# A change to a kernel

A Trainium2 kernel in raw Bass. Each change is traced through the code before it is run; then its result is given, and at the end why.

## The inputs

From the reference program:

~~~python
D_MODEL = 1024
BATCH = 1
SEQ = 512
DEPTH = 2
DEC_BATCH = 1
DEC_SEQ = 256
PAST_LEN = 128
HEAD_DIM = 64
N_ATT_HEADS = 8
N_KV_HEADS = 2
ATT_WIDTH = N_ATT_HEADS * HEAD_DIM
KV_WIDTH = N_KV_HEADS * HEAD_DIM
WINDOW = 128
BLOCK = 128
ROT_DIM = HEAD_DIM // 4
ROPE_THETA = 500000.0
MLSTM_WIDTH = D_MODEL - ATT_WIDTH
N_MLSTM_HEADS = 4
MLSTM_HEAD_DIM = MLSTM_WIDTH // N_MLSTM_HEADS
CHUNK = 128
CONV_WIDTH = 3
MIX_WIDTH = ATT_WIDTH + MLSTM_WIDTH
OFF_AQ = 0
OFF_AK = OFF_AQ + ATT_WIDTH
OFF_AV = OFF_AK + KV_WIDTH
OFF_MQ = OFF_AV + KV_WIDTH
OFF_MK = OFF_MQ + MLSTM_WIDTH
OFF_MV = OFF_MK + MLSTM_WIDTH
OFF_MO = OFF_MV + MLSTM_WIDTH
OFF_G = OFF_MO + MLSTM_WIDTH
N_GATE_COLS = 4 * N_MLSTM_HEADS
IN_WIDTH = OFF_G + N_GATE_COLS
N_MEM = 256
N_X_HEADS = 4
X_HEAD_DIM = D_MODEL // N_X_HEADS
N_EXPERTS = 16
N_GROUPS = 4
EXPERTS_PER_GROUP = N_EXPERTS // N_GROUPS
TOP_K = 2
D_FF_EXPERT = 512
MOE_BLOCK = 128
ALPHA = (2.0 * DEPTH) ** 0.25
BETA = (8.0 * DEPTH) ** -0.25
~~~

The reference program's inputs, by name, type and shape:

~~~text
x_prompt: float32 [1, 512, 1024]
x_sample: float32 [1, 256, 1024]
mem_prompt: float32 [1, 256, 1024]
mem_sample: float32 [1, 256, 1024]
w_in: float32 [2, 1024, 2832]
gate_bias: float32 [2, 16]
conv_w: float32 [2, 3, 1024]
conv_b: float32 [2, 1024]
attn_sink: float32 [2, 8]
attn_norm_g: float32 [2, 512]
mlstm_norm_g: float32 [2, 512]
w_out: float32 [2, 1024, 1024]
ln1_g: float32 [2, 1024]
ln1_b: float32 [2, 1024]
wq_mem: float32 [2, 1024, 1024]
wkv_mem: float32 [2, 1024, 2048]
wo_mem: float32 [2, 1024, 1024]
ln2_g: float32 [2, 1024]
ln2_b: float32 [2, 1024]
router_w: float32 [1024, 16]
router_bias: float32 [16]
w_gate: float32 [2, 16, 1024, 512]
w_up: float32 [2, 16, 1024, 512]
w_down: float32 [2, 16, 512, 1024]
ln3_g: float32 [2, 1024]
ln3_b: float32 [2, 1024]
~~~

## The kernel

This version passes the check below. Parts that the changes do not touch are left out, as marked.

~~~python
from contextlib import ExitStack
import numpy as np
import concourse.bass as bass
from concourse import mybir
F32 = mybir.dt.float32
F32R = mybir.dt.float32r
I32 = mybir.dt.int32
U32 = mybir.dt.uint32
ALU = mybir.AluOpType
ACT = mybir.ActivationFunctionType
AX = mybir.AxisListType
P = 128
DEPTH = 2
D = 1024
KD = D // P
SEQS = (512, 256)
T = sum(SEQS)
NC = T // P
# ... lines 19 to 38 left out
NE = 16
# ... lines 40 to 42 left out
BLOCKS = (2 * T - NE) // P + NE
XBLOCKS = BLOCKS + 2
EXPERT_ROWS = T
EXPERT_BLOCKS = EXPERT_ROWS // P
ID_COLS = 16
ALPHA = (2.0 * DEPTH) ** 0.25
NEG = -1e30
SLOTS = 3
# ... lines 51 to 112 left out
ROUTER_ORDER = ([("wx", 4, 0), ("wx", 4, 1)] + [("x3", c, h) for c in range(4) for h in range(2)] + [("rl", 0), ("wx", 5, 0),
                ("x3", 4, 0), ("x3", 4, 1), ("rl", 1), ("rk", 0), ("wx", 5, 1), ("rk", 1), ("x3", 5, 0), ("x3", 5, 1),
# ... lines 115 to 121 left out
def tile_plan():
# ... lines 123 to 133 left out
    for k in ("gi", "gf", "gs", "kt0", "kt1"):
# ... lines 135 to 174 left out
    for j in range(KD):
        for s in range(2):
            add(("qx", j, s), every)
    add(("sx", 0), (0, 1, 2))
    add(("sx", 1), (0, 1, 2))
    for i in range(12):
# ... lines 181 to 183 left out
        if i % 4 == 3:
            for m in range(4):
                add(("ox", i // 4, m), (3, 4))
            if i // 4:
                for c in (2 * (i // 4) - 2, 2 * (i // 4) - 1):
                    for h in range(2):
                        add(("wx", c, h), (5, 6, 7))
    for key in ROUTER_ORDER:
        add(key, {"wx": (5, 6, 7), "x3": (0, 1, 2), "rl": (4,), "rk": (3,)}[key[0]])
# ... lines 193 to 198 left out
UNITS = [
# ... lines 200 to 202 left out
    ("wv1", ("vm", 3, 1)), ("wq0", ("qx", 3, 1)), ("wq1", ("qx", KD - 1, 1)),
    ("wx0", ("wx", NC - 1, 1)), ("wx1", ("wx", NC - 1, 1)),
]
UNIT = {name: n for n, (name, _) in enumerate(UNITS)}
AHEAD = SLOTS
assert DEPTH == 2 and [name for name, _ in UNITS[:AHEAD]] == ["kvg", "q", "mk"]
def build_program(nc, x_prompt, x_sample, mem_prompt, mem_sample, w_in, gate_bias, conv_w, conv_b, attn_sink,
                  attn_norm_g, mlstm_norm_g, w_out, ln1_g, ln1_b, wq_mem, wkv_mem, wo_mem, ln2_g, ln2_b,
                  router_w, router_bias, w_gate, w_up, w_down, ln3_g, ln3_b, consts, y_prompt, y_sample,
                  stop_after=None):
    x_rows = nc.dram_tensor("x_rows", [T, D], F32).ap()
    slot_tokens = nc.dram_tensor("slot_tokens", [NE * EXPERT_ROWS, ID_COLS], F32).ap()
    slots_y = nc.dram_tensor("slots_y", [BLOCKS * P, D], F32).ap()
    with ExitStack() as ctx:
# ... lines 217 to 222 left out
        def lsem(name):
            s = sem(name)
            layer_sems.append(s)
            return s
# ... lines 227 to 235 left out
        ring = sb("weight_slots", SLOTS * 4096)
        y_t, y_parts = sb_both("mixed", NC * D)
        y = y_t[:, :].rearrange("p (c d) -> p c d", c=NC)
        qx = y_t[:, :].rearrange("p (k t) -> p k t", k=KD)
# ... lines 240 to 254 left out
        block_tokens = sb("block_tokens", ID_COLS)
# ... lines 256 to 259 left out
        def unit_view(name, cols, k=KD):
            s = UNIT[name] % SLOTS
            return ring[:, s * 4096:s * 4096 + k * cols].rearrange("p (k n) -> p k n", k=k)
# ... lines 263 to 305 left out
        NS_ = NC * NE
# ... lines 307 to 310 left out
        r_nb, r_end, r_start, r_slot = rt(NE), rt(NE), rt(NE), rt(NS_)
        r_cmp, r_cmp2 = rt(XBLOCKS * NE), rt(XBLOCKS * NE)
        r_be, r_bei, r_first, r_row = rt(XBLOCKS), rt(XBLOCKS, I32), rt(XBLOCKS), rt(XBLOCKS, I32)
        r_nbi = rt(1, I32)
# ... lines 315 to 322 left out
        x_in = [sem(f"x_loaded{i}") for i in range(3)]
# ... lines 324 to 345 left out
        s_masked = lsem("scores_masked")
        m_ready = lsem("row_max_ready")
        p_ready = lsem("probs_ready")
        cv_exp = lsem("conv_exp_ready")
        cv_used = lsem("conv_exp_used")
        o_exp = lsem("o_exp_ready")
        att_rs = lsem("attention_rms_ready")
        y_att = lsem("attention_half_ready")
        d_exp = lsem("decay_ready")
        d_masked = lsem("decay_masked")
        sw_ready = lsem("weights_ready")
        h_rs = lsem("h_rms_ready")
        y_ml = lsem("mlstm_half_ready")
        ln_var = lsem("ln_variance_ready")
        ln_rstd = lsem("ln_rstd_ready")
        x_ready = lsem("x_ready")
        xm_ready = lsem("cross_max_ready")
        xe_ready = lsem("cross_exp_ready")
        xp_ready = lsem("cross_probs_ready")
        sig_ready = lsem("router_exp_ready")
        mask_ready = lsem("expert_mask_ready")
        ids_loaded = lsem("block_tokens_loaded")
        tokens_loaded = lsem("token_numbers_loaded")
        slots_ready = lsem("slots_ready")
        ids_ready = lsem("block_experts_ready")
        y_ids_ready = lsem("output_slots_ready")
# ... lines 372 to 378 stand in the diff
        d_loaded = lsem("down_weights_loaded")
        xT_filled = lsem("block_xT_filled")
        xT_ready = lsem("block_xT_ready")
        g_filled = lsem("block_gate_filled")
        g_ready = lsem("block_silu_ready")
        u_filled = lsem("block_up_filled")
        ul_filled = lsem("block_up_left_filled")
        hl_done = lsem("block_h_left_ready")
        h_done = lsem("block_h_ready")
        hTl_filled = lsem("block_hT_left_filled")
        hTl_ready = lsem("block_hT_left_ready")
        hT_filled = lsem("block_hT_filled")
        hT_ready = lsem("block_hT_ready")
        y_filled = lsem("block_y_filled")
        yl_ready = lsem("block_y_left_ready")
        yr_ready = lsem("block_y_right_ready")
        y_stored = lsem("block_y_stored")
        all_stored = lsem("all_blocks_stored")
        mem_hi = lsem("memory_high_part_ready")
        w_hi = lsem("weights_high_part_ready")
        w_lo = lsem("weights_low_part_ready")
        ln_gained = lsem("layer_output_times_gain")
        ln_scaled = lsem("layer_output_scaled")
        x_out = lsem("layer_output_ready")
        def tile_filled(eng, key):
            b, use = TILES[key]
            eng.wait_ge(filled[b], use + 1)
# ... lines 406 to 421 left out
        def load_ahead(sp, layer):
# ... lines 423 to 426 left out
            for n, off in ((1, 0), (2, OFF_MK)):
                v = unit_view(UNITS[n][0], 512)
# ... lines 429 to 470 left out
        with nc.Fori(0, DEPTH) as l:
            with nc.Block() as block:
                @block.sync
                def _(sp):
                    def load_unit(name, last, n):
                        s = n % SLOTS
                        tile_filled(sp, UNITS[n - SLOTS][1])
                        if name == "mem":
                            v = ring[:, s * 4096:(s + 1) * 4096].rearrange("p (m d) -> p m d", m=2 * MC)
                            sp.dma_start(v[:, 0:MC, :], mem_prompt[0].rearrange("(m p) d -> p m d", p=P)).then_inc(unit_loaded[s], 16)
                            sp.dma_start(v[:, MC:2 * MC, :], mem_sample[0].rearrange("(m p) d -> p m d", p=P)).then_inc(unit_loaded[s], 16)
                            return
                        w, off = {"mq": (w_in, OFF_MQ), "mv": (w_in, OFF_MV),
                                  "mo": (w_in, OFF_MO), "wo0": (w_out, 0), "wo1": (w_out, 512), "wk0": (wkv_mem, 0),
                                  "wk1": (wkv_mem, 512), "wv0": (wkv_mem, 1024), "wv1": (wkv_mem, 1536),
                                  "wq0": (wq_mem, 0), "wq1": (wq_mem, 512), "wx0": (wo_mem, 0), "wx1": (wo_mem, 512)}[name]
                        src = w[l].rearrange("(k p) n -> p k n", p=P)[:, :, off:off + 512]
                        v = unit_view(name, 512)
                        for h in range(2):
                            sp.dma_start(v[:, 4 * h:4 * h + 4, :], src[:, 4 * h:4 * h + 4, :]).then_inc(unit_loaded[s], 16)
                    for n, (name, last) in enumerate(UNITS[AHEAD:], AHEAD):
                        load_unit(name, last, n)
                        if n == AHEAD + 1:
                            sp.wait_ge(zeros_made, 1)
                            with sp.If(l < 1):
                                each = NE * EXPERT_ROWS * ID_COLS // (P * 512)
                                sp.dma_start(slot_tokens.rearrange("(p r) n -> p (r n)", p=P).rearrange("p (b n) -> p b n", b=each),
                                             zero_rows.unsqueeze(1).broadcast_to([P, each, 512])).then_inc(zeros_stored, 16)
                                for h in range(2):
                                    sp.dma_start(slots_y.rearrange("(b p) d -> p b d", p=P)[:, :, 512 * h:512 * h + 512],
# ... lines 501 to 533 stand in the diff
                        sp.wait_ge(u_filled, n_blocks + 1)
                        sp.wait_ge(y_filled, 2 * n_blocks + 1)
                        load_ahead(sp, nc.s_assert_within(l + 1, 1, DEPTH - 1, skip_runtime_bounds_check_because="only before the last layer"))
                    with sp.If(l > DEPTH - 2):
                        for c in range(NC):
                            out = (y_prompt, y_sample)[SEQ_OF[c]]
                            sp.wait_ge(x_out, c + 1)
                            sp.dma_start(out[0].rearrange("(c p) d -> c p d", p=P)[c - BASE[SEQ_OF[c]]], x[:, c, :]).then_inc(out_stored, 16)
                @block.gpsimd
                def _(pool):
                    nc.gpsimd.memset(va[:, :, :, MD:MD + 1], 1.0).then_inc(ones_made, 1)
                    m = 0
                    for g, (h, s) in enumerate(ML_GROUPS):
                        for sc in range(CHUNKS[s]):
                            for d in range(2):
                                pool.wait_ge(d_exp, m + 1)
                                diag = dec[:, m // 2 % 2, d, 0:P] if d == 0 else dec[:, m // 2 % 2, d, sc * P:(sc + 1) * P]
                                sign = 1 if d == 0 else -1
                                nc.gpsimd.affine_select(out=diag, in_=diag, compare_op=ALU.is_ge, fill=0.0, base=0,
                                                        pattern=[[sign, P]], channel_multiplier=-sign).then_inc(d_masked, 1)
                                m += 1
                    pool.wait_ge(zeros_stored, 48)
                    pool.wait_ge(tokens_loaded, 16)
                    for g, (c0, n) in enumerate(ROUTER_PARTS):
                        pool.wait_ge(slots_ready, g + 1)
                        for c in range(c0, c0 + n):
                            for a in range(2):
                                nc.gpsimd.indirect_dma_start(
# ... lines 562 to 580 stand in the diff
                    pool.wait_ge(all_stored, 1)
                    for c in range(NC):
                        for a in range(2):
                            nc.gpsimd.indirect_dma_start(
                                gath[:, a, c, :], None, slots_y[:, :],
                                bass.IndirectOffsetOnAxis(ap=y_ids[:, a * NC + c:a * NC + c + 1].bitcast(U32), axis=0)).then_inc(gathered[c], 16)
                    pool.wait_ge(ln_rows_loaded[2], 32)
                    for c in range(NC):
                        pool.wait_ge(ln_scaled, c + 1)
                        nc.gpsimd.tensor_tensor(x[:, c, :], x[:, c, :], lnb, ALU.add).then_inc(x_out, 1)
# ... lines 591 to 597 stand in the diff
                    steps = [0]
                    def step(ins):
                        steps[0] += 1
                        ins.then_inc(act_done, 1)
                        act.wait_ge(act_done, steps[0])
                    signals = {}
                    def own(sem_):
                        signals[sem_.name] = signals.get(sem_.name, 0) + 1
                        act.wait_ge(sem_, signals[sem_.name])
                    def rstd(out, var, n, scale, eps):
                        step(nc.scalar.activation(out, var, ACT.Ln, bias=eps, scale=scale))
                        return nc.scalar.activation(out, out, ACT.Exp, scale=-0.5)
                    def drain_copy(key, out, cols, parts=P):
                        tile_filled(act, key)
                        nc.scalar.activation(out, bank_of(key)[0:parts, 0:cols], ACT.Copy).then_inc(drain_sem(key), 1)
                        tile_drained(act, key)
                    act.preload_act_table_set("natural_log_exp_and_others")
                    for dst, src in ((gbias[:, :], gate_bias), (sink[:, :], attn_sink), (gmix[:, 0:ATT], attn_norm_g),
                                     (gmix[:, ATT:D], mlstm_norm_g)):
                        act.dma_start(dst, src[l].partition_broadcast(P)).then_inc(rows_loaded, 16)
                    act.dma_start(z[0:24, 0:P], conv_w[l].rearrange("t (j p) -> (t j) p", p=P)).then_inc(taps_loaded, 16)
                    act.dma_start(z[24:32, 0:P], conv_b[l].rearrange("(j p) -> j p", p=P)).then_inc(taps_loaded, 16)
                    for c in range(NC):
                        tile_filled(act, ("q", c))
                        nc.scalar.activation(y[:, c, 0:ATT].rearrange("p (j t d) -> p t j d", j=GRP, t=NKV),
                                             bank_of(("q", c))[:, :].rearrange("p (t j d) -> p t j d", j=GRP, t=NKV),
                                             ACT.Copy).then_inc(drain_sem(("q", c)), 1)
# ... lines 625 to 627 left out
                    tile_filled(act, ("gs",))
                    step(nc.scalar.activation(rows[:, 0, 512:T], bank_of(("gs",))[0:8, 0:256], ACT.Copy))
                    nc.scalar.activation(rows[:, 1, 512:T], bank_of(("gs",))[0:8, 256:512], ACT.Copy).then_inc(drain_sem(("gs",)), 1)
                    tile_drained(act, ("gs",))
                    tile_drained(act, ("gf",))
                    tile_drained(act, ("gs",))
# ... lines 634 to 637 left out
                    for c in range(NC):
                        key = ("qt", c)
                        tile_filled(act, key)
# ... lines 641 to 646 left out
                    def stream_tile(key):
# ... lines 648 to 656 left out
                        elif key[0] == "v":
                            tile_filled(act, key)
# ... lines 659 to 661 left out
                        else:
                            tile_filled(act, key)
# ... lines 664 to 671 left out
                    for i in range(13):
                        w = slot_tiles(i)
                        if i:
                            n = keys_of(GROUP_ORDER[i - 1][0])[1] * P
                            for j in range(GRP):
                                key = ("pt", i - 1, j)
                                tile_filled(act, key)
# ... lines 679 to 695 left out
                    def drain_turned(key, c, h):
                        tile_filled(act, key)
# ... lines 698 to 701 left out
                    for g in range(10):
                        if g < 8:
                            h, s = ML_GROUPS[g]
                            n = CHUNKS[s]
                            for d in range(2):
                                key = ("rb", g, d)
                                tile_filled(act, key)
# ... lines 709 to 754 left out
                    for k in range(KD):
                        key = ("mt", k)
                        tile_filled(act, key)
# ... lines 758 to 763 left out
                    def split_quarter(q):
# ... lines 765 to 767 left out
                        tile_filled(act, ("wo", NC - 1, 1) if q == 1 else QUARTERS[q - 2][1] if q > 1 else ("mt", KD - 1))
# ... lines 769 to 773 left out
                    for q in range(8):
                        for key in QUARTERS[q]:
                            if key[0] == "km":
                                drain_copy(key, km[:, key[1], :], 512)
                            else:
                                tile_filled(act, key)
# ... lines 780 to 789 left out
                    for j in range(KD):
                        for s in range(2):
                            lo = BASE[s] * P
                            drain_copy(("qx", j, s), qx[:, j, lo:lo + SEQS[s]], SEQS[s])
                    def cross_tail(cp):
                        for m in range(0, 4, 2):
                            key = ("ox", cp, m)
                            tile_filled(act, key)
# ... lines 798 to 804 left out
                    for i in range(12):
                        act.wait_ge(xm_ready, i + 1)
                        key = ("sx", i)
                        if i >= 2:
                            tile_filled(act, ("px", i - 2))
# ... lines 810 to 819 left out
                        if i:
                            c, hp = X_ITEMS[i - 1]
                            key = ("px", i - 1)
                            tile_filled(act, key)
                            if (i - 1) % 4 == 0 and i > 1:
                                tile_filled(act, ("ox", (i - 1) // 4 - 1, 3))
                            nc.scalar.activation(xpt[:, 2 * hp:2 * hp + 2, :, (c % 2) * P:(c % 2 + 1) * P],
                                                 bank_of(key)[:, :].rearrange("p (h m t) -> p h m t", h=2, m=MC),
                                                 ACT.Copy).then_inc(drain_sem(key), 1)
                            tile_drained(act, key)
                        if i and (i - 1) % 4 == 3:
                            cross_tail((i - 1) // 4)
                    c, hp = X_ITEMS[11]
                    key = ("px", 11)
                    tile_filled(act, key)
                    nc.scalar.activation(xpt[:, 2 * hp:2 * hp + 2, :, P:2 * P],
                                         bank_of(key)[:, :].rearrange("p (h m t) -> p h m t", h=2, m=MC),
                                         ACT.Copy).then_inc(drain_sem(key), 1)
                    tile_drained(act, key)
                    cross_tail(2)
                    for key in ROUTER_ORDER:
                        if key[0] == "wx" and key[2] == 1:
                            ln_scale(xl + key[1])
                        elif key[0] == "x3":
                            drain_turned(key, key[1], key[2])
                        elif key[0] == "rl":
                            c0, n = ROUTER_PARTS[key[1]]
                            tile_filled(act, key)
                            nc.scalar.activation(r_s[:, c0 * NE:(c0 + n) * NE], bank_of(key)[:, 0:n * NE], ACT.Exp,
                                                 scale=-1.0).then_inc(drain_sem(key), 1)
                            tile_drained(act, key)
# ... lines 851 to 857 stand in the diff
                    def block_xT():
                        nc.scalar.activation(xbT[:, 0:4, :], banks[0][:, :].rearrange("p (k t) -> p k t", k=4), ACT.Copy)
                        nc.scalar.activation(xbT[:, 4:8, :], banks[1][:, :].rearrange("p (k t) -> p k t", k=4),
                                             ACT.Copy).then_inc(xT_ready, 1)
                        own(xT_ready)
                    act.preload_act_table(ACT.Silu)
                    act.wait_ge(xT_filled, 2)
                    block_xT()
                    with act.Fori(0, n_blocks) as b:
                        act.wait_ge(h_done, b + 1)
                        act.wait_ge(g_filled, b + 2)
                        nc.scalar.activation(gact, banks[2][:, :], ACT.Silu).then_inc(g_ready, 1)
                        act.wait_ge(hTl_filled, b + 1)
                        nc.scalar.activation(hbT[:, 0:2, :], banks[4][:, 0:256].rearrange("p (k t) -> p k t", k=2), ACT.Copy).then_inc(hTl_ready, 1)
                        act.wait_ge(xT_filled, 2 * b + 4)
                        block_xT()
                        act.wait_ge(hT_filled, b + 1)
                        nc.scalar.activation(hbT[:, 2:4, :], banks[3][:, 256:512].rearrange("p (k t) -> p k t", k=2), ACT.Copy).then_inc(hT_ready, 1)
                        act.wait_ge(y_stored, 16 * b + 16)
                        act.wait_ge(y_filled, 2 * b + 2)
                        nc.scalar.activation(yb[:, 0:512], banks[5][:, :], ACT.Copy).then_inc(yl_ready, 1)
                        act.wait_ge(yl_ready, b + 2)
                        act.wait_ge(yr_ready, b + 2)
                        act.dma_start(slots_y.rearrange("(b p) d -> b p d", p=P)[b], yb).then_inc(y_stored, 16)
                    act.preload_act_table_set("natural_log_exp_and_others")
                    for c in range(NC + 1):
                        if c < NC:
# ... lines 885 to 888 left out
                        if c:
                            for h in range(2):
                                key = ("xn", c - 1, h)
                                tile_filled(act, key)
# ... lines 893 to 896 left out
                def _(dve):
                    steps = [0]
                    def step(ins):
                        steps[0] += 1
                        ins.then_inc(dve_done, 1)
                        dve.wait_ge(dve_done, steps[0])
# ... lines 903 to 907 left out
                    def drain_xT(key, c):
                        tile_filled(dve, key)
# ... lines 910 to 914 left out
                    for c in range(NC):
                        key = ("kvg", c)
                        tile_filled(dve, key)
# ... lines 918 to 943 left out
                    for key, lo, n in ((("kt0",), 0, 512), (("kt1",), 512, 256)):
                        tile_filled(dve, key)
                        v.tensor_copy(kT[:, lo:lo + n], bank_of(key)[:, 0:n]).then_inc(drain_sem(key), 1)
                        tile_drained(dve, key)
                    tile_filled(dve, ("cw",))
# ... lines 949 to 954 left out
                    def scans(src_a, src_b, op0, op1, out):
                        for lo, n in ((0, 512), (512, 256)):
                            w = slice(lo, lo + n)
                            v.tensor_tensor_scan(r[2][:, w], src_a[:, w], src_b[:, w], 0.0, op0, op1)
                            back = slice(lo + n - 1, lo - 1 if lo else None, -1)
# ... lines 960 to 977 left out
                    def stream_tile(key):
                        i = STREAM.index(key)
                        if key[0] == "cv":
# ... lines 981 to 984 left out
                            tile_filled(dve, key)
# ... lines 986 to 1002 left out
                    for i in range(13):
# ... lines 1004 to 1009 left out
                        if i < 12:
# ... lines 1011 to 1013 left out
                            if i:
                                tile_filled(dve, ("pt", i - 1, 3))
                            else:
                                tile_filled(dve, ("cw",))
                            for j in range(GRP):
                                key = ("sc", i, j)
                                tile_filled(dve, key)
# ... lines 1021 to 1034 left out
                        if i == 0:
                            key = ("zt",)
                            tile_filled(dve, key)
# ... lines 1038 to 1043 left out
                        if i:
                            c, n = GROUP_ORDER[i - 1]
                            key = ("pv", i - 1)
                            tile_filled(dve, key)
# ... lines 1048 to 1062 left out
                    for g in range(10):
                        if g < 8:
                            h, s = ML_GROUPS[g]
                            n = CHUNKS[s]
                            for sc in range(n):
                                key = ("st", g, sc)
                                tile_filled(dve, key)
# ... lines 1070 to 1081 left out
                        if 1 <= g < 9:
                            gg = g - 1
                            h, s = ML_GROUPS[gg]
                            for t in range(CHUNKS[s]):
                                key = ("nm", gg, t)
                                c = BASE[s] + t
                                tile_filled(dve, key)
# ... lines 1089 to 1126 left out
                    def residual_half(c, name, h):
                        key = (name, c, h)
                        tile_filled(dve, key)
# ... lines 1130 to 1160 left out
                    def cross_max(i):
                        o = X_STATS[i % 3]
                        key = ("sx", i)
                        tile_filled(dve, key)
# ... lines 1165 to 1178 left out
                    for i in range(12):
# ... lines 1180 to 1182 left out
                        if i % 4 == 3:
                            cp = i // 4
                            for mm in (1, 3):
                                key = ("ox", cp, mm)
                                tile_filled(dve, key)
# ... lines 1188 to 1190 left out
                            if cp:
                                for c in (2 * cp - 2, 2 * cp - 1):
                                    residual_ln(NC + c, c, "wx")
# ... lines 1194 to 1234 left out
                    def place(g):
                        c0, n = ROUTER_PARTS[g]
                        key = ("rk", g)
                        slot, m_, t1 = part(r_slot, c0, n), part(r_m, c0, n), r_t1[:, 0:n * NE]
                        sa, sb_ = r_slots[:, c0:c0 + n], r_slots[:, NC + c0:NC + c0 + n]
                        tile_filled(dve, key)
                        if g == 2:
                            v.tensor_copy(r_end, bank_of(key)[:, NE:2 * NE])
                        v.tensor_tensor(by_chunk(slot, n), by_chunk(bank_of(key)[:, 0:n * NE], n),
                                        to_chunks(cst[:, C_BASE:C_BASE + NE], n), ALU.add).then_inc(drain_sem(key), 1)
                        tile_drained(dve, key)
                        step(v.tensor_tensor(t1, slot, m_, ALU.mult))
                        step(v.tensor_reduce(sb_, by_chunk(t1, n), AX.X, ALU.max))
                        v.tensor_copy(slot_ids[:, NC + c0:NC + c0 + n], sb_)
                        step(v.scalar_tensor_tensor(out=t1, in0=slot, scalar=FAR, in1=m_, op0=ALU.subtract, op1=ALU.mult))
                        step(v.tensor_reduce(sa, by_chunk(t1, n), AX.X, ALU.min))
                        step(v.tensor_scalar(sa, sa, FAR, None, ALU.add))
                        v.tensor_copy(slot_ids[:, c0:c0 + n], sa).then_inc(slots_ready, 1)
                        own(slots_ready)
                    residual_ln(NC + 4, 4, "wx")
                    choose(0)
                    residual_half(5, "wx", 0)
                    choose(1)
                    place(0)
                    residual_half(5, "wx", 1)
                    tile_drained(dve, ("wx", 5, 0))
                    tile_drained(dve, ("wx", 5, 1))
                    ln_stats(NC + 5, 5)
                    ln_apply(NC + 5, 5)
                    place(1)
                    choose(2)
                    place(2)
                    cmp_ = r_cmp[:, 0:NE * NC].rearrange("p (e j) -> p e j", e=NE)
# ... lines 1268 to 1273 stand in the diff
                    shape = [P, XBLOCKS, NE]
                    block = cst[:, C_IOTA:C_IOTA + XBLOCKS]
                    v.tensor_tensor(cmp_, block.unsqueeze(2).broadcast_to(shape), r_end.unsqueeze(1).broadcast_to(shape), ALU.is_ge)
                    step(v.tensor_tensor(cmp2, block.unsqueeze(2).broadcast_to(shape),
                                         r_start.unsqueeze(1).broadcast_to(shape), ALU.is_ge))
                    v.tensor_reduce(r_be, cmp_, AX.X, ALU.add)
                    step(v.tensor_tensor(cmp2, cmp2, r_start.unsqueeze(1).broadcast_to(shape), ALU.mult))
                    v.tensor_scalar(r_be, r_be, float(NE - 1), None, ALU.min)
                    step(v.tensor_reduce(r_first, cmp2, AX.X, ALU.max))
                    step(v.tensor_tensor(r_first, block, r_first, ALU.subtract))
                    step(v.tensor_scalar(r_first, r_first, float(EXPERT_BLOCKS - 1), None, ALU.min))
                    v.tensor_copy(r_bei, r_be)
                    v.scalar_tensor_tensor(out=r_row, in0=r_be, scalar=float(EXPERT_BLOCKS), in1=r_first, op0=ALU.mult, op1=ALU.add)
                    v.tensor_copy(r_nbi, r_end[:, NE - 1:NE]).then_inc(ids_ready, 1)
                    own(ids_ready)
                    sa, sb_ = r_slots[:, 0:NC], r_slots[:, NC:2 * NC]
                    step(v.scalar_tensor_tensor(out=r_move, in0=r_start, scalar=float(P), in1=cst[:, C_BASE:C_BASE + NE],
                                                op0=ALU.mult, op1=ALU.subtract))
                    step(v.tensor_tensor(by_chunk(r_slot, NC), by_chunk(r_slot, NC), to_chunks(r_move, NC), ALU.add))
                    step(v.tensor_tensor(r_t1, r_slot, r_m, ALU.mult))
                    step(v.tensor_reduce(sb_, by_chunk(r_t1, NC), AX.X, ALU.max))
                    v.tensor_copy(y_ids[:, NC:2 * NC], sb_)
                    step(v.scalar_tensor_tensor(out=r_t1, in0=r_slot, scalar=FAR, in1=r_m, op0=ALU.subtract, op1=ALU.mult))
                    step(v.tensor_reduce(sa, by_chunk(r_t1, NC), AX.X, ALU.min))
                    step(v.tensor_scalar(sa, sa, FAR, None, ALU.add))
                    v.tensor_copy(y_ids[:, 0:NC], sa).then_inc(y_ids_ready, 1)
                    own(y_ids_ready)
                    step(v.tensor_tensor(r_w, r_s, r_m, ALU.mult))
                    step(v.tensor_reduce(r_sum, by_chunk(r_w, NC), AX.X, ALU.add))
                    step(v.reciprocal(r_sum, r_sum))
                    step(v.tensor_tensor(by_chunk(r_w, NC), by_chunk(r_w, NC), r_sum.unsqueeze(2).broadcast_to([P, NC, NE]), ALU.mult))
                    for a, s_ in ((0, sa), (1, sb_)):
                        step(v.tensor_tensor(by_chunk(r_t1, NC), by_chunk(r_slot, NC), s_.unsqueeze(2).broadcast_to([P, NC, NE]), ALU.is_equal))
                        step(v.tensor_tensor(r_t1, r_t1, r_w, ALU.mult))
                        step(v.tensor_reduce(gw[:, a * NC:(a + 1) * NC], by_chunk(r_t1, NC), AX.X, ALU.add))
                    dve.wait_ge(x_saved, 16 * NC)
# ... lines 1310 to 1316 stand in the diff
                        dve.wait_ge(g_ready, b + 2)
                        dve.wait_ge(ul_filled, b + 1)
                        v.tensor_tensor(hb[:, 0:256], gact[:, 0:256], banks[3][:, 0:256], ALU.mult).then_inc(hl_done, 1)
                        dve.wait_ge(u_filled, b + 2)
                        v.tensor_tensor(hb[:, 256:512], gact[:, 256:512], banks[7][:, 0:256], ALU.mult).then_inc(h_done, 1)
                        dve.wait_ge(y_stored, 16 * b + 16)
                        dve.wait_ge(y_filled, 2 * b + 3)
                        v.tensor_copy(yb[:, 512:D], banks[6][:, :]).then_inc(yr_ready, 1)
                    dve.wait_ge(ln_rows_loaded[2], 32)
                    for c in range(NC):
                        dve.wait_ge(gathered[c], l * 32 + 32)
                        xc = x[:, c, :]
                        for a in range(2):
                            step(v.scalar_tensor_tensor(out=xc, in0=gath[:, a, c, :], scalar=gw[:, a * NC + c:a * NC + c + 1],
                                                        in1=xc, op0=ALU.mult, op1=ALU.add))
                        if c >= 2:
                            dve.wait_ge(ln_scaled, c - 1)
                        ln_stats(2 * NC + c, c)
                        o = 40 + 2 * (c % 2)
                        v.scalar_tensor_tensor(out=xc, in0=xc, scalar=st[:, o:o + 1], in1=lng,
                                               op0=ALU.subtract, op1=ALU.mult).then_inc(ln_gained, 1)
                @block.tensor
                def _(pe):
                    def take(key):
                        b, use = TILES[key]
                        if use:
                            pe.wait_ge(drained[b], use)
# ... lines 1344 to 1363 left out
                    wv = unit_view("kvg", 272)
                    for c in range(NC):
                        product(("kvg", c), 272, lambda k: xT[:, k, c * P:(c + 1) * P], lambda k: wv[:, k, :])
                    unit_ready("q")
                    wv = unit_view("q", 512)
                    for c in range(NC):
                        product(("q", c), 512, lambda k: xT[:, k, c * P:(c + 1) * P], lambda k: wv[:, k, :])
# ... lines 1371 to 1378 left out
                    ps = take(("gs",))
# ... lines 1380 to 1383 left out
                    done(ins, ("gs",))
# ... lines 1385 to 1397 left out
                    def turn_gates():
                        pe.wait_ge(z_ready, 2)
                        ps = take(("zt",))
                        for a, row in ((0, 4), (1, 5)):
                            for c in range(NC):
                                o = a * 48 + c * 8
                                ins = pe.transpose(ps[:, o:o + 8], rows[:, row, c * P:(c + 1) * P], ident[0:8, 0:8])
# ... lines 1405 to 1421 left out
                    for i in range(13):
# ... lines 1423 to 1431 left out
                        if i < 12:
                            c, n = GROUP_ORDER[i]
                            k0, nb, _ = keys_of(c)
                            hp = slice(n * HD, (n + 1) * HD)
# ... lines 1436 to 1499 left out
                    mem = ring[:, s_ * 4096:(s_ + 1) * 4096].rearrange("p (m d) -> p m d", m=2 * MC)
# ... lines 1501 to 1545 left out
                    for j in range(KD):
# ... lines 1547 to 1549 left out
                        for s in range(2):
                            lo = BASE[s] * P
                            product(("qx", j, s), SEQS[s], lambda k: w[:, k, (j % 4) * P:(j % 4 + 1) * P],
                                    lambda k: xT[:, k, lo:lo + SEQS[s]])
                    tile_drained(pe, ("qx", KD - 1, 0))
                    tile_drained(pe, ("qx", KD - 1, 1))
                    def cross_scores(i):
# ... lines 1557 to 1560 left out
                        for h in range(2):
                            for k in range(2):
                                j = 2 * (2 * hp + h) + k
                                ins = pe.matmul(ps[:, h * NMEM:(h + 1) * NMEM], qx[:, j, c * P:(c + 1) * P],
# ... lines 1565 to 1567 left out
                    def cross_half(c, h):
                        product(("wx", c, h), 512, lambda k: xT[:, k, c * P:(c + 1) * P], lambda k: w2[h][:, k, :])
# ... lines 1570 to 1608 left out
                    for key in ROUTER_ORDER:
                        if key[0] == "wx":
# ... lines 1611 to 1617 left out
                            ps = take(key)
                            for c in range(c0, c0 + n):
                                for h in range(2):
                                    tile_drained(pe, ("x3", c, h))
                                for k in range(KD):
                                    ins = pe.matmul(ps[:, (c - c0) * NE:(c - c0 + 1) * NE], xT[:, k, c * P:(c + 1) * P], rw[:, k, :],
                                                    start=(k == 0), stop=(k == KD - 1))
                            done(ins, key)
                        else:
                            g = key[1]
                            c0, n = ROUTER_PARTS[g]
                            pe.wait_ge(mask_ready, g + 1)
                            ps = take(key)
                            for c in range(c0, c0 + n):
                                out = ps[:, (c - c0) * NE:(c - c0 + 1) * NE]
                                if g == 0:
                                    ins = pe.matmul(out, strict, mask(c), start=True, stop=(c == 0))
                                    for q in range(c):
                                        ins = pe.matmul(out, ones, mask(q), start=False, stop=(q == c - 1))
                                else:
                                    before = r_before[:, (g - 1) * NE:g * NE]
                                    pe.matmul(out, strict, mask(c), start=True, stop=False)
                                    ins = pe.matmul(out, ones, before, start=False, stop=True)
                            if g == 2:
                                out = ps[:, NE:2 * NE]
                                pe.matmul(out, ones, before, start=True, stop=False)
# ... lines 1644 to 1650 stand in the diff
                    for bk in range(8):
                        pe.wait_ge(drained[bk], USES_BEFORE_EXPERTS[bk])
                    def turn_block():
                        for h in range(2):
                            for k in range(4):
                                q = 4 * h + k
                                ins = pe.transpose(banks[h][:, k * P:(k + 1) * P], xb[:, q * P:(q + 1) * P], ident)
                            ins.then_inc(xT_filled, 1)
                    wg = ring[:, 2 * 4096:3 * 4096].rearrange("p (k n) -> p k n", k=KD)
                    wu = ring[:, 0:4096].rearrange("p (k n) -> p k n", k=KD)
                    wd = ring[:, 4096:2 * 4096].rearrange("p (k n) -> p k n", k=4)
                    pe.wait_ge(x_loaded, 16)
                    turn_block()
                    with pe.Fori(0, n_blocks) as b:
                        pe.wait_ge(xT_ready, b + 1)
                        pe.wait_ge(g_loaded, 16 * b + 16)
                        pe.wait_ge(g_ready, b + 1)
                        for k in range(KD):
                            ins = pe.matmul(banks[2][:, :], xbT[:, k, :], wg[:, k, :], start=(k == 0), stop=(k == KD - 1))
                        ins.then_inc(g_filled, 1)
                        pe.wait_ge(u_loaded, 16 * b + 16)
                        pe.wait_ge(h_done, b + 1)
                        for h, bank, signal in ((0, 3, ul_filled), (1, 7, u_filled)):
                            for k in range(KD):
                                ins = pe.matmul(banks[bank][:, 0:256], xbT[:, k, :], wu[:, k, 256 * h:256 * h + 256],
                                                start=(k == 0), stop=(k == KD - 1))
                            ins.then_inc(signal, 1)
# ... lines 1678 to 1681 left out
                        pe.wait_ge(x_loaded, 16 * b + 32)
# ... lines 1683 to 1687 left out
                        pe.wait_ge(d_loaded, 16 * b + 16)
# ... lines 1689 to 1709 left out
_INS = ["x_prompt", "x_sample", "mem_prompt", "mem_sample", "w_in", "gate_bias", "conv_w", "conv_b", "attn_sink",
        "attn_norm_g", "mlstm_norm_g", "w_out", "ln1_g", "ln1_b", "wq_mem", "wkv_mem", "wo_mem", "ln2_g", "ln2_b",
        "router_w", "router_bias", "w_gate", "w_up", "w_down", "ln3_g", "ln3_b"]
# ... lines 1713 to 1727 left out
~~~

## The check

Each version is built for the chip and then run in the instruction-level simulator with its race detector on. The run must end, and the outputs must be finite and agree with the reference within bounds. A version can fail by a data race, a semaphore race, a deadlock, NaN or inf, wrong values, a read of memory that it has not written, or a refusal by the build. The simulator fills memory that was never written with NaN and refuses most reads of bytes that still belong to an earlier tile. The race detector takes semaphore waits and drains, with what follows from them, as order. Queue order serves between TensorE's matmuls and transposes, except in the row-tile case below; on another engine it does not order a compute instruction's write after an earlier compute instruction's read, whatever the distance. It also counts as data races, when nothing orders them, two engines on one PSUM bank and 32-partition quadrant, reads included; two matmuls from different row tiles of one tiling mode into one bank and quadrant; and two Pool instructions in which different Q7 cores both read or both write the same 16 partitions, the cores being counted from each operand's start partition. A wait on an engine's compute instruction covers its earlier compute instructions. Most reads of SBUF or PSUM bytes last written under another tensor's name are refused, padding included.

## Change 1, to the kernel above

~~~diff
--- before.py
+++ after.py
@@ -372,7 +372,6 @@
         scattered = lsem("slots_scattered")
         x_saved = lsem("x_rows_saved")
         gather_turn = lsem("block_gather_turn")
-        load_turn = lsem("block_tokens_turn")
         x_loaded = lsem("block_x_loaded")
         g_loaded = lsem("gate_weights_loaded")
         u_loaded = lsem("up_weights_loaded")
@@ -501,33 +500,31 @@
                                                  zero_rows.unsqueeze(1).broadcast_to([P, BLOCKS, 512])).then_inc(zeros_stored, 16)
                     tile_filled(sp, ("rb", 7, 1))
                     sp.dma_start(rrow[:, 0:NC * ID_COLS], consts[:, C_ALL:C_ROWS]).then_inc(tokens_loaded, 16)
-                    for c in range(NC):
+                    def load_experts(w, e, slot, k, signal):
+                        wv = ring[:, slot * 4096:(slot + 1) * 4096].rearrange("p (k n) -> p k n", k=k)
+                        sp.dma_start(wv, w[l, e].rearrange("(k p) n -> p k n", p=P)).then_inc(signal, 16)
+                    gs, us, ds = 2, 0, 1
+                    tile_filled(sp, ("qx", KD - 1, 1))
+                    load_experts(w_gate, 0, gs, KD, g_loaded)
+                    def save_x(c):
                         sp.wait_ge(x_ready, NC + c + 1)
                         sp.dma_start(x_rows[c * P:(c + 1) * P, :], x[:, c, :]).then_inc(x_saved, 16)
+                    for c in range(NC - 1):
+                        save_x(c)
+                    tile_filled(sp, ("wx", NC - 1, 1))
+                    load_experts(w_up, 0, us, KD, u_loaded)
+                    load_experts(w_down, 0, ds, 4, d_loaded)
+                    save_x(NC - 1)
                     sp.wait_ge(ids_ready, 1)
-                    n_blocks = sp.value_load(r_nbi[0:1, 0:1], min_val=1, max_val=BLOCKS)
-                    tile_filled(sp, UNITS[-1][1])
-                    sp.wait_ge(scattered, 16 * 2 * NC)
-                    by_block = slot_tokens.rearrange("(b p) n -> b p n", p=P)
-                    def load_tokens(at):
-                        row = sp.value_load(r_row[0:1, at], min_val=0, max_val=NE * EXPERT_BLOCKS - 1)
-                        sp.dma_start(block_tokens[:, :], by_block[row, :, :]).then_inc(ids_loaded, 16)
-                    load_tokens(slice(0, 1))
-                    gs, us, ds = 2, 0, 1
-                    with sp.Fori(0, n_blocks) as b:
+                    n_blocks = sp.value_load(r_nbi[0:1, 0:1], min_val=NE, max_val=BLOCKS)
+                    with sp.Fori(1, n_blocks) as b:
                         e = sp.value_load(r_bei[0:1, bass.ds(b, 1)], min_val=0, max_val=NE - 1)
-                        sp.wait_ge(x_loaded, 16 * b + 16)
-                        sp.sem_inc(load_turn, 1)
-                        load_tokens(bass.ds(b + 1, 1))
-                        wv = ring[:, gs * 4096:(gs + 1) * 4096].rearrange("p (k n) -> p k n", k=KD)
                         sp.wait_ge(g_filled, b + 1)
-                        sp.dma_start(wv, w_gate[l, e].rearrange("(k p) n -> p k n", p=P)).then_inc(g_loaded, 16)
-                        wv = ring[:, us * 4096:(us + 1) * 4096].rearrange("p (k n) -> p k n", k=KD)
+                        load_experts(w_gate, e, gs, KD, g_loaded)
                         sp.wait_ge(u_filled, b + 1)
-                        sp.dma_start(wv, w_up[l, e].rearrange("(k p) n -> p k n", p=P)).then_inc(u_loaded, 16)
-                        wv = ring[:, ds * 4096:(ds + 1) * 4096].rearrange("p (k n) -> p k n", k=4)
+                        load_experts(w_up, e, us, KD, u_loaded)
                         sp.wait_ge(y_filled, 2 * b + 1)
-                        sp.dma_start(wv, w_down[l, e].rearrange("(k p) n -> p k n", p=P)).then_inc(d_loaded, 16)
+                        load_experts(w_down, e, ds, 4, d_loaded)
                     with sp.If(l < DEPTH - 1):
                         sp.wait_ge(ln_gained, 2)
                         sp.wait_ge(g_filled, n_blocks + 1)
@@ -562,19 +559,30 @@
                                     slot_tokens[:, :], bass.IndirectOffsetOnAxis(ap=slot_ids[:, a * NC + c:a * NC + c + 1].bitcast(U32), axis=0),
                                     tokens[:, c, :], None).then_inc(scattered, 16)
                     pool.wait_ge(ids_ready, 1)
-                    n_blocks = pool.value_load(r_nbi[0:1, 0:1], min_val=1, max_val=BLOCKS)
+                    n_blocks = pool.value_load(r_nbi[0:1, 0:1], min_val=NE, max_val=BLOCKS)
+                    by_block = slot_tokens.rearrange("(b p) n -> b p n", p=P)
+                    def load_tokens(at):
+                        row = pool.value_load(r_row[0:1, at], min_val=0, max_val=NE * EXPERT_BLOCKS - 1)
+                        nc.gpsimd.dma_start(block_tokens[:, :], by_block[row, :, :]).then_inc(ids_loaded, 16)
                     def gather_block():
                         nc.gpsimd.indirect_dma_start(
                             xb, None, x_rows[:, :],
                             bass.IndirectOffsetOnAxis(ap=block_tokens[:, 0:1].bitcast(U32), axis=0)).then_inc(x_loaded, 16)
+                    pool.wait_ge(scattered, 16 * 2 * NC)
+                    load_tokens(slice(0, 1))
                     pool.wait_ge(x_saved, 16 * NC)
                     pool.wait_ge(ids_loaded, 16)
                     gather_block()
+                    pool.wait_ge(x_loaded, 16)
+                    load_tokens(slice(1, 2))
                     with pool.Fori(0, n_blocks) as b:
                         pool.wait_ge(xT_filled, 2 * b + 2)
                         pool.wait_ge(ids_loaded, 16 * b + 32)
                         pool.sem_inc(gather_turn, 1)
                         gather_block()
+                        pool.wait_ge(x_loaded, 16 * b + 32)
+                        pool.sem_inc(gather_turn, 1)
+                        load_tokens(bass.ds(b + 2, 1))
                     pool.wait_ge(y_ids_ready, 1)
                     pool.wait_ge(y_stored, 16 * n_blocks + 16)
                     pool.sem_inc(all_stored, 1)
@@ -591,7 +599,7 @@
                     for c in range(NC):
                         pool.wait_ge(gathered[c], l * 32 + 32)
                     pool.sem_inc(gather_turn, 1)
-                    for s in (scattered, x_loaded):
+                    for s in (scattered, x_loaded, ids_loaded):
                         nc.gpsimd.dma_reset(range(s.num, s.num + 1))
                 @block.scalar
                 def _(act):
@@ -851,7 +859,7 @@
                     act.wait_ge(x_ready, 2 * NC)
                     load_ln(2, ln3_g, ln3_b)
                     act.wait_ge(ids_ready, 1)
-                    n_blocks = act.value_load(r_nbi[0:1, 0:1], min_val=1, max_val=BLOCKS)
+                    n_blocks = act.value_load(r_nbi[0:1, 0:1], min_val=NE, max_val=BLOCKS)
                     act.sem_inc(g_ready, 1)
                     act.sem_inc(yl_ready, 1)
                     act.sem_inc(y_stored, 16)
@@ -1268,6 +1276,7 @@
                     step(v.tensor_tensor(cmp_, r_end.unsqueeze(2).broadcast_to([P, NE, NC]),
                                          cst[:, C_STEP:C_STEP + NC].unsqueeze(1).broadcast_to([P, NE, NC]), ALU.is_gt))
                     step(v.tensor_reduce(r_nb, cmp_, AX.X, ALU.add))
+                    step(v.tensor_scalar(r_nb, r_nb, 1.0, None, ALU.max))
                     step(v.tensor_tensor_scan(r_end, cst[:, C_ONES:C_ONES + NE], r_nb, 0.0, ALU.mult, ALU.add))
                     step(v.tensor_tensor(r_start, r_end, r_nb, ALU.subtract))
                     cmp_, cmp2 = (a[:, :].rearrange("p (b e) -> p b e", e=NE) for a in (r_cmp, r_cmp2))
@@ -1310,7 +1319,7 @@
                     for c in range(NC):
                         step(v.tensor_scalar(x[:, c, :], x[:, c, :], ALPHA, None, ALU.mult))
                     dve.wait_ge(ids_ready, 1)
-                    n_blocks = dve.value_load(r_nbi[0:1, 0:1], min_val=1, max_val=BLOCKS)
+                    n_blocks = dve.value_load(r_nbi[0:1, 0:1], min_val=NE, max_val=BLOCKS)
                     dve.sem_inc(h_done, 1)
                     dve.sem_inc(yr_ready, 1)
                     with dve.Fori(0, n_blocks) as b:
@@ -1644,7 +1653,7 @@
                                 ins = pe.matmul(out, ones, mask(NC - 1), start=False, stop=True)
                             done(ins, key)
                     pe.wait_ge(ids_ready, 1)
-                    n_blocks = pe.value_load(r_nbi[0:1, 0:1], min_val=1, max_val=BLOCKS)
+                    n_blocks = pe.value_load(r_nbi[0:1, 0:1], min_val=NE, max_val=BLOCKS)
                     pe.sem_inc(g_filled, 1)
                     pe.sem_inc(u_filled, 1)
                     pe.sem_inc(y_filled, 1)
~~~

### Trace

1. The hunks in order.
- Hunk 1 removes the semaphore `load_turn`.
- Hunk 2, SP: expert 0's weights load early into ring slots 2, 0, 1 (`g_loaded`, `u_loaded`, `d_loaded`). `save_x` is split around them, the loop runs from 1, and the token loads leave SP.
- Hunk 3, Pool: `load_tokens` moves here. It touches `r_row`, `block_tokens`, `ids_loaded`, `x_loaded`, `gather_turn`, and reads index `b + 2`.
- Hunk 4 adds `ids_loaded` to the Pool `dma_reset` list.
- Hunk 5 changes `min_val` to 16 on ACT; hunks 7 and 8 do the same on DVE and PE.
- Hunk 6, DVE: `r_nb = max(r_nb, 1)`.

2. Sizes. T = 768 and NC = 6. BLOCKS = 1520 // 128 + 16 = 27, XBLOCKS = 29, EXPERT_BLOCKS = 6. `scattered` ends at 16·12 = 192 and `x_saved` at 96.

3. Which units hold the slots when the early loads start? UNITS has 3 entries ahead plus the 13 named in the `w, off` table; "mem" makes one more. That is 3 + 13 + 1 = 17 units, indices 0 to 16. The tail gives wq0 = 13 (slot 1), wq1 = 14 (slot 2), wx0 = 15 (slot 0), wx1 = 16 (slot 1).
- The gate load writes slot 2. Its last tenant is wq1, whose last reader is `("qx", KD - 1, 1)`. The line `tile_filled(sp, ("qx", KD - 1, 1))` matches.
- The up load writes slot 0 (wx0) and the down load slot 1 (wx1). `UNITS` lists `("wx", NC - 1, 1)` for both, and `tile_filled(sp, ("wx", NC - 1, 1))` precedes both loads.
- In ROUTER_ORDER `("wx", 5, 0)` comes before `("wx", 5, 1)`, so the wait covers the earlier products.
- The writes stay under the tensor name `ring`. Each slot's overwrite follows its last reader.

4. Can the new SP order block? `save_x(0..4)` waits for `x_ready` 7 to 11, then comes the `wx` 5,1 wait, then `save_x(5)` waits for 12. The `wx` products depend on unit loads that SP issued earlier in the unit loop. `x_saved` is waited for only after routing: DVE `wait_ge(x_saved, 16 * NC)` and Pool. No wait in this stretch points back at a later SP instruction.

5. Weight semaphores with the loop from 1. The early loads bring each semaphore to 16, and PE trip 0 waits for `16*0+16`.
- SP trip b = 1 waits `g_filled >= 2`: PE's `sem_inc` plus the block 0 gate matmuls. It then raises `g_loaded` to 32, which PE trip 1 needs.
- `u_filled >= 2` works the same way. `y_filled >= 3` is the seed plus both halves of block 0.
- The last trip n−1 reaches 16n, the same total as before.
- Each load is issued after PE has passed the wait on the previous count, so only one DMA is in flight per semaphore.

6. Is block 0 always expert 0? With `max(r_nb, 1)`, `r_end[0] >= 1`. `r_be[0]` counts the experts with 0 ≥ `r_end[e]`, which is none, so it is expert 0 and the early load is right. The new step is wrapped in `step`, so it is ordered with the reduce before it and the scan after it.

7. Does the block count stay within 16 to 27? Each expert costs max(1, ceil(n_e/128)) ≤ 1 + max(n_e − 1, 0)/128. With k non-empty experts the sum of (n_e − 1) is 1536 − k. That can exceed the 1520 in the formula for BLOCKS, so the bound needs checking.
- A token picks two distinct experts, so n_e ≤ 768 and k ≥ 2.
- The total is at most 16 + floor((1536 − k)/128). For k ≥ 1 that is 16 + 11 = 27.
- The minimum is 16, so `min_val=NE` holds.

8. An empty expert's block reads `slot_tokens` rows that were zero-filled at layer 0, or stale valid ids in layer 1. Those rows gather real `x_rows`, and the block's output lands in `slots_y[b]`, which no `y_ids` entry names. `r_move` uses the same `r_start`, so the slots stay consistent. `r_first` takes the largest start ≤ block, and starts are now strictly increasing. Partly filled blocks are read from the same zeroed table.

9. Index range of `r_row`. The last trip reads b + 2 = n + 1 ≤ 28, inside 29 entries, all written by the `scalar_tensor_tensor` covered by `ids_ready`. For blocks ≥ n, `r_be` is capped at 15 and `r_first` at 5, so row ≤ 15·6 + 5 = 95 = `max_val`. Pool waits for `ids_ready` before its first `value_load`.

10. `block_tokens` hazards on Pool.
- L0 follows `scattered >= 192`, the full count, so the scatters have landed.
- G0 follows `ids_loaded >= 16`. L1 follows `x_loaded >= 16`.
- Trip 0: `xT_filled >= 2` and `ids_loaded >= 32`, then G1, then `x_loaded >= 32`, then L2.
- Trip 5: waits 112, G6, waits 112, L7.
- Trip n−1: G(n), `x_loaded >= 16n+16`, then L(n+1).
- Every overwrite waits for the gather's full completion count. The Trainium skill's "DMA: Bandwidth & Descriptors" page says this full count is the only sound DMA order. Each semaphore has one DMA in flight.

11. Is there a cycle with PE? Pool trip b needs `xT_filled >= 2b+2`: the seed (ACT's first wait is for 2, so the counts are two per `turn_block`), reached by turning block b. Correction: no seed is needed, since block 0's turn gives 2. PE's turn of block b+1 waits `x_loaded >= 16b+32`, which G(b+1) supplies. The chain advances on each trip.

12. The trailing load. The old code issued loads at indices 0 to n, so n+1 loads and a final count of 16n+16. Pool's last wait, `16(n−1)+32` = 16n+16, consumed all of them.
- The new code issues loads at indices 0 to n+1, so n+2 loads and a final count of 16n+32.
- The highest printed wait on `ids_loaded` is still 16n+16. Nothing waits for L(n+1).
- Pool's later waits are on `y_ids_ready`, `y_stored`, `all_stored`, `ln_rows_loaded`, `ln_scaled` and `gathered`. None follows from that DMA's completion, and the same skill page says that queue sharing does not order DMAs.

13. What meets the unwaited increment? `ids_loaded` is an `lsem`, a per-layer semaphore, and its waits restart at 16 in layer 1. Pool ends the layer with `dma_reset` over `ids_loaded`.
- The other two semaphores in that list are fully waited first: `scattered` at 192 and `x_loaded` at 16n+16, both on Pool. `ids_loaded` is not.
- The lines that clear the layer semaphores are left out, and the Trainium skill does not say whether `dma_reset` waits for outstanding transfers.
- On the printed lines, the last +16 is unordered with the reset. A late arrival could satisfy layer 1's `ids_loaded >= 16`.
- Layer 1's L0 also rewrites `block_tokens` with no order against that load, but this comes later.

14. Removed lines. The `load_turn` increment had no printed waiter, and its definition goes with it. SP's `scattered` wait moved to Pool, which does the reading. `gather_turn` now rises twice per trip and has no printed waiter. SP's DMAs after the loop depend on neither. Pool plain DMA from DRAM to SBUF in float32 is legal.

15. Weighing. Slots, counts, bounds and values close in steps 3 to 11. The open fault is the extra token load of steps 12 and 13: an increment on `ids_loaded` that no wait consumes before the end-of-layer reset. It occurs on every schedule at the end of layer 0, ahead of the possible write-after-write on `block_tokens` in layer 1. A drain hidden in the reset or the block end could close it. The forecast is a semaphore race.

Verdict before the run: it fails with a semaphore race (chance of passing: 42 in 100).

### Result

The version passed the check.

## Why change 1 passed

A near version failed with a data race:

~~~text
RaceCondition: Single-core race (core 0)
WRITE(block_tokens) without proper synchronization with prior op READ(block_tokens) that updates block_x_loaded to 16, but this WRITE only waited on block_x_loaded >= 0. The current op is SDMA packets on SWDGE queue 0 (qPoolDynamic) engines 0,1,2,3,4,5,6,7,8,9,10,11,12,13,14,15 (#14 on engine 0).
[cut]
~~~

From that version to this one:

~~~diff
--- before.py
+++ after.py
@@ -574,4 +574,5 @@
                     pool.wait_ge(ids_loaded, 16)
                     gather_block()
+                    pool.wait_ge(x_loaded, 16)
                     load_tokens(slice(1, 2))
                     with pool.Fori(0, n_blocks) as b:
@@ -580,4 +581,6 @@
                         pool.sem_inc(gather_turn, 1)
                         gather_block()
+                        pool.wait_ge(x_loaded, 16 * b + 32)
+                        pool.sem_inc(gather_turn, 1)
                         load_tokens(bass.ds(b + 2, 1))
                     pool.wait_ge(y_ids_ready, 1)
~~~

The easiest place to break was `block_tokens`. It is a single buffer that each gather reads as offsets, and the change now refills it from Pool's own queue. The message's READ "updates block_x_loaded to 16", which is the first `gather_block()`. The WRITE that waited only on ">= 0" is likely `load_tokens(slice(1, 2))`. The line `pool.wait_ge(x_loaded, 16)` orders the two. In the loop, `pool.wait_ge(x_loaded, 16 * b + 32)` does the same before `load_tokens(bass.ds(b + 2, 1))`; its removal alone was not run. The original kernel had SP's `sp.wait_ge(x_loaded, 16 * b + 16)` for this.

The rule comes from the message and agrees with the Trainium skill's "DMA: Bandwidth & Descriptors": a shared queue does not order a refill of an index buffer after the gather that reads it, while the gather's full completion count does.

The trailing load remains in the passing version. It takes `ids_loaded` to 16n+32, while the highest printed wait is 16n+16, and nothing was reported. That page also says all 16 engines post a SWDGE increment, each landing after that engine's earlier writes. So `pool.wait_ge(gathered[c], l * 32 + 32)`, on later Pool gathers and ahead of `dma_reset`, likely covers the load. Whether the checker credits that wait, the reset or a drain is not shown. No chip run was made.

The trace in hindsight. Step 10 closed the real hazard. The counts in step 12 are right, but its claim "None follows from that DMA's completion" was not tested. It applied the page's warning about issuing a dependent DMA on the same queue to a different case: a full wait on a later DMA. The `gathered[c]` gathers are issued on Pool after the trailing load, and Pool waits for their full count just above `dma_reset`. By the strongly ordered increment rule, that wait likely places the last +16 before the reset. Step 13's "unordered with the reset" is therefore unsupported, and so is its write-after-write on `block_tokens`. Step 13 admitted that the behaviour of `dma_reset` was unknown, yet step 15 forecast a failure "on every schedule". The change also added `ids_loaded` to the reset list, beside the other per-layer semaphores shown raised by Pool DMAs. The other steps recount correctly.

To carry over. When an index-buffer load moves onto the queue of the gather that reads it, check that each refill waits for the previous gather's full count. Before calling a trailing GpSimd DMA unordered with a reset, check whether the full count of a later GpSimd DMA is waited first.
